# A change to a kernel

A Trainium2 kernel in raw Bass. Each change is traced through the code before it is run; then its result is given, and at the end why.

## The inputs

From the reference program:

~~~python
D_MODEL = 1024
BATCH = 1
SEQ = 256
DEPTH = 2
CONV_CH = D_MODEL // 2
CONV_WIDTH = 31
NSA_HEADS = 8
NSA_KV_HEADS = 2
HEAD_DIM = (D_MODEL // 2) // NSA_HEADS
CMP_BLOCK = 32
CMP_STRIDE = 16
CMP_HIDDEN = 256
SEL_BLOCK = 64
SEL_TOP_N = 16
WINDOW = 512
Q_BLOCK = 128
FORCE_SCORE = 1e4
SHORT_CONV_WIDTH = 3
MEM_LEN = 256
XA_HEADS = 4
XA_HEAD_DIM = D_MODEL // XA_HEADS
N_GROUPS = 4
EXPERTS_PER_GROUP = 8
N_EXPERTS = N_GROUPS * EXPERTS_PER_GROUP
EXPERT_HIDDEN = D_MODEL // 2
EXPERT_TOP_K = 2
DISPATCH_ROWS = 256
DN_ALPHA = (2 * DEPTH) ** 0.25
DN_BETA = (8 * DEPTH) ** -0.25
LN_EPS = 1e-5
NEG_INF = -1e30
KV_COLS = NSA_KV_HEADS * HEAD_DIM
EVEN_SPLIT_SIZES = (CONV_CH, CONV_CH, NSA_HEADS * HEAD_DIM, KV_COLS, KV_COLS, KV_COLS, KV_COLS, KV_COLS, KV_COLS, 3 * NSA_HEADS)
EVEN_IN_COLS = sum(EVEN_SPLIT_SIZES)
kernel_name = 'hybrid_conformer_nsa_shortconv_hmoe'
~~~

The reference program's inputs, by name, type and shape:

~~~text
x: float32 [1, 256, 1024]
mem: float32 [1, 256, 1024]
mem_wk: float32 [1024, 1024]
mem_wv: float32 [1024, 1024]
ev_w_in: float32 [1, 1024, 2328]
ev_conv_w: float32 [1, 31, 512]
ev_conv_b: float32 [1, 512]
ev_cnorm_g: float32 [1, 512]
ev_cnorm_b: float32 [1, 512]
ev_cmp_pe_k: float32 [1, 32, 64]
ev_cmp_w1_k: float32 [1, 2048, 256]
ev_cmp_w2_k: float32 [1, 256, 64]
ev_cmp_pe_v: float32 [1, 32, 64]
ev_cmp_w1_v: float32 [1, 2048, 256]
ev_cmp_w2_v: float32 [1, 256, 64]
ev_w_out: float32 [1, 1024, 1024]
od_w_in: float32 [1, 1024, 3072]
od_conv_w: float32 [1, 3, 1024]
od_w_out: float32 [1, 1024, 1024]
ln_mix_g: float32 [2, 1024]
ln_mix_b: float32 [2, 1024]
xa_wq: float32 [2, 1024, 1024]
xa_wo: float32 [2, 1024, 1024]
ln_xa_g: float32 [2, 1024]
ln_xa_b: float32 [2, 1024]
moe_wg: float32 [2, 1024, 4]
moe_bg: float32 [2, 4]
moe_we: float32 [2, 1024, 4, 8]
moe_be: float32 [2, 4, 8]
moe_w1: float32 [2, 32, 1024, 512]
moe_w3: float32 [2, 32, 1024, 512]
moe_w2: float32 [2, 32, 512, 1024]
ln_ffn_g: float32 [2, 1024]
ln_ffn_b: float32 [2, 1024]
~~~

## The kernel

This version passes the check below. Parts that the changes do not touch are left out, as marked.

~~~python
import math
from contextlib import ExitStack
import concourse.bass as bass
from concourse import mybir
F32 = mybir.dt.float32
BF16 = mybir.dt.bfloat16
U32 = mybir.dt.uint32
I32 = mybir.dt.int32
ACT = mybir.ActivationFunctionType
ALU = mybir.AluOpType
AX = mybir.AxisListType.X
P = 128
D = 1024
S = 256
TT = S // P
KC = D // P
DEPTH = 2
CONV_CH = D // 2
CC = CONV_CH // P
TAPS = 31
PAD = TAPS - 1
HEADS = 8
HD = (D // 2) // HEADS
CMP_STRIDE = 16
NCMP = (S - 32) // CMP_STRIDE + 1
XH = 4
NG = 4
EPG = 8
NE = NG * EPG
# ... lines 30 to 44 left out
class Steps:
    def __init__(self, eng, sem):
        self.eng, self.sem, self.n = eng, sem, 0
    def mark(self, ins):
        ins.then_inc(self.sem, 1)
        self.n += 1
        return self.n
    def wait(self, n=None):
        self.eng.wait_ge(self.sem, self.n if n is None else n)
    def do(self, ins):
        self.mark(ins)
        self.wait()
def program(nc, T, out):
    ctx = ExitStack()
    with ctx:
        def sb(name, shape, dt=F32):
            return ctx.enter_context(nc.sbuf_tensor(name, shape, dt))
        def sem(name):
            return ctx.enter_context(nc.semaphore(name))
# ... lines 64 to 74 left out
            return found
        qT, aT, kT, blocks = views("slot6", (CC, S), (CC, PAD + S), (2, 2 * S), (2, 16, 2, 16))
        prob, probT = views("slot7", (2, 2, 2 * S), (2, 2, TT, S))
        x = sb("x", [P, TT, D])
        xT = sb("xT", [P, KC, S])
        memT, oT = views("slot8", (KC, S), (KC, S))
        qxT = memT
        mem_kT = sb("mem_kT", [P, KC, S])
# ... lines 83 to 88 stand in the diff
        pcT = sb("pcT", [16, 2, S])
        k_cmpT = sb("k_cmpT", [P, 2, 16])
        v_cmp = sb("v_cmp", [16, 2, HD])
        ghidT = sb("ghidT", [P, 2, 64])
        w2c = sb("w2c", [P, 2, 2, HD])
        gates = sb("gates", [P, TT, 24])
        stat = sb("stat", [P, 64])
        scr = sb("scr", [P, 2, S])
        ident = sb("ident", [P, P])
# ... lines 98 to 102 left out
        causal16 = sb("causal16", [P, P], BF16)
        ident16 = sb("ident16", [P, P], BF16)
# ... lines 105 to 113 left out
        cw = sb("cw", [P, TAPS * CC])
# ... lines 115 to 159 left out
        banks = [ctx.enter_context(nc.psum_tensor(f"bank{i}", [P, 512], F32)) for i in range(8)]
# ... lines 161 to 183 left out
        convt_ready = sem("convt_ready")
        a_out = sem("a_out")
        z_ready = sem("z_ready")
        blocks_ready = sem("blocks_ready")
        gelu_tanh = sem("gelu_tanh")
        gelu_out = sem("gelu_out")
        neg_max = sem("neg_max")
        prob_ready = sem("prob_ready")
        cmax = sem("cmax")
        cexp = sem("cexp")
        cprob = sem("cprob")
        od_c = sem("od_c")
        ln_stats = sem("ln_stats")
        ln_rstd = sem("ln_rstd")
        n_ready = sem("n_ready")
        row_scale = [sem(f"row_scale{t}") for t in range(TT)]
        bank_stats = sem("bank_stats")
        act_plain = [sem(f"act_plain{t}") for t in range(TT)]
        dve_plain = sem("dve_plain")
        out_ready = sem("out_ready")
        x_ready = [sem(f"x_ready{t}") for t in range(TT)]
        xT_half = sem("xT_half")
# ... lines 206 to 234 left out
        bank_of, fills, rotation = {}, [0] * 8, [0]
# ... lines 236 to 243 left out
        def claim(pe, key, bank=None):
            b = rotation[0] if bank is None else bank
            if bank is None:
                rotation[0] = (b + 1) % 8
            if fills[b]:
                pe.wait_ge(bank_drained[b], fills[b])
            fills[b] += 1
            bank_of[key] = (b, fills[b])
            return banks[b]
        def filled(ins, key):
            ins.then_inc(bank_filled[bank_of[key][0]], 1)
        def wait_filled(eng, key):
            b, n = bank_of[key]
            eng.wait_ge(bank_filled[b], n)
            return banks[b]
        def drained(ins, key):
            ins.then_inc(bank_drained[bank_of[key][0]], 1)
        def wait_drained(eng, key):
            b, n = bank_of[key]
            eng.wait_ge(bank_drained[b], n)
# ... lines 264 to 270 left out
        def _(sp):
# ... lines 272 to 302 left out
            sp.dma_start(gb[:, :, :], T["mem"][0].rearrange("(t p) d -> p t d", p=P)).then_inc(mem_loaded, 16)
            load_cols("q", T["ev_w_in"][0], 1024)
            sp.dma_start(rows1[0:TAPS * CC, :], T["ev_conv_w"][0].rearrange("j (c p) -> (j c) p", p=P)).then_inc(rows_loaded, 16)
            for c, n in ((C_CB, "ev_conv_b"), (C_CG, "ev_cnorm_g"), (C_CN, "ev_cnorm_b")):
                sp.dma_start(rows2[c:c + CC, :], T[n][0].rearrange("(c p) -> c p", p=P)).then_inc(rows_loaded, 16)
# ... lines 308 to 376 left out
        def _(pe):
            mm = nc.tensor.matmul
# ... lines 379 to 469 left out
            for j in range(2):
                ps = claim(pe, ("q", j))
                for c in range(2):
                    ins = by_weight(None, "q", (2 * j + c) * P, xT, ps[:, c * S:(c + 1) * S], 512)
                filled(ins, ("q", j))
# ... lines 475 to 479 left out
            ps = claim(pe, ("z",))
            for b in range(2):
                for k in range(KC):
                    ins = mm(ps[:, b * S:(b + 1) * S], wkv[:, k, b * P:(b + 1) * P], xT[:, k, :], start=(k == 0), stop=(k == KC - 1))
            filled(ins, ("z",))
            ps = claim(pe, ("k",))
            for b, (w, c0) in enumerate(((wkv, 2 * P), (wkw, 0))):
                for k in range(KC):
                    ins = mm(ps[:, b * S:(b + 1) * S], w[:, k, c0:c0 + P], xT[:, k, :], start=(k == 0), stop=(k == KC - 1))
            filled(ins, ("k",))
            for t in range(TT):
                ps = claim(pe, ("v", t))
                for k in range(KC):
                    mm(ps[:, 0:P], xT[:, k, t * P:(t + 1) * P], wkv[:, k, 3 * P:4 * P], start=(k == 0), stop=(k == KC - 1))
                for k in range(KC):
                    ins = mm(ps[:, P:P + 152], xT[:, k, t * P:(t + 1) * P], wkw[:, k, P:280], start=(k == 0), stop=(k == KC - 1))
                filled(ins, ("v", t))
            signal_release("kv", ("v", TT - 1))
            release(pe.nop(), "kw")
            wait_xT(("mem",))
            for j in range(4):
# ... lines 501 to 503 left out
                ps = claim(pe, ("mk", j))
                for c in range(2):
                    ins = by_weight(None, wkey, ((2 * j + c) % 4) * P, memT, ps[:, c * S:(c + 1) * S], 512)
                filled(ins, ("mk", j))
                if j % 2:
                    signal_release(wkey, ("mk", j))
                if j == 2:
                    pe.wait_ge(consts_ready, 2)
                    ps = claim(pe, ("cmean",))
                    for c in range(CC):
                        pe.wait_ge(conv_ready, c + 1)
                        ins = mm(ps[:, 0:S], onesc[:, :], oT[:, c, :], start=(c == 0), stop=(c == CC - 1))
                    filled(ins, ("cmean",))
            ps = claim(pe, ("cvar",))
            for c in range(CC):
                pe.wait_ge(sq_ready, c + 1)
                ins = mm(ps[:, 0:S], onesc[:, :], aT[:, c, PAD:PAD + S], start=(c == 0), stop=(c == CC - 1))
            filled(ins, ("cvar",))
            pe.wait_ge(blocks_ready, 4)
            ps = claim(pe, ("ch",))
            for b in range(2):
                wait_loaded(pe, f"c{b}")
            for j in range(16):
                for b in range(2):
                    w = slot(f"c{b}").rearrange("p (j n) -> p j n", j=16)
                    ins = mm(ps[b * 32:(b + 1) * 32, 0:S], blocks[:, b, j, :, :].rearrange("p g n -> p (g n)"), w[:, j, :],
                             start=(j == 0), stop=(j == 15))
# ... lines 531 to 578 stand in the diff
                for k in range(KC):
                    ins = mm(ps[:, :], memT[:, k, t * P:(t + 1) * P], w[:, k, :], start=(k == 0), stop=(k == KC - 1))
                filled(ins, ("mv", t, h))
            wait_loaded(pe, "mv0")
            memory_values(0, 0)
            pe.wait_ge(gelu_out, 1)
            ps = claim(pe, ("chT",))
            for c in range(2):
                ins = nc.tensor.transpose(ps[:, c * 64:(c + 1) * 64], ghid[:, c * P:(c + 1) * P], ident[0:64, 0:64])
            filled(ins, ("chT",))
# ... lines 589 to 592 left out
            ps = claim(pe, ("c2",))
            for g in range(2):
                for h in range(2):
                    for r in range(2):
                        mm(ps[r * HD:(r + 1) * HD, g * 16:g * 16 + NCMP], w2c[:, 0, h, :],
                           ghidT[:, h, g * 16:g * 16 + NCMP], start=(h == 0), stop=(h == 1))
            for g in range(2):
                for h in range(2):
                    ins = mm(ps[0:NCMP, 64 + g * HD:64 + (g + 1) * HD], ghidT[:, h, 32 + g * 16:32 + g * 16 + NCMP],
                             w2c[:, 1, h, :], start=(h == 0), stop=(h == 1))
            filled(ins, ("c2",))
# ... lines 604 to 608 left out
            for r in range(2):
                ps = claim(pe, ("sc", r))
                rr = slice(r * HD, (r + 1) * HD)
                for t in range(TT):
                    for c in range(CC):
                        ins = mm(ps[:, (t * CC + c) * 16:(t * CC + c) * 16 + NCMP], qT[rr, c, t * P:(t + 1) * P],
                                 k_cmpT[rr, c // 2, 0:NCMP], start=True, stop=True)
                filled(ins, ("sc", r))
# ... lines 617 to 634 stand in the diff
            for L in range(DEPTH):
                if L == 1:
                    for h in range(2):
                        for part in "chb":
                            wait_loaded(pe, f"od_{part}{h}")
                        for c in range(4):
                            ps = claim(pe, ("odc", 4 * h + c))
                            by_weight(("n", 2) if h == 0 and c == 0 else None, f"od_c{h}", c * P, xT, ps[:, 0:S], 512)
                            filled(by_weight(None, f"od_h{h}", c * P, xT, ps[:, S:2 * S], 512), ("odc", 4 * h + c))
                            ps = claim(pe, ("odb", 4 * h + c))
                            filled(by_weight(None, f"od_b{h}", c * P, xT, ps[:, 0:S], 512), ("odb", 4 * h + c))
# ... lines 646 to 652 left out
                for j in range(4):
# ... lines 654 to 656 left out
                    ps = claim(pe, ("xq", L, j))
                    for c in range(2):
                        ins = by_weight(("n", 3 * L) if j + c == 0 else None, wkey, ((2 * j + c) % 4) * P, xT, ps[:, c * S:(c + 1) * S], 512)
                    filled(ins, ("xq", L, j))
# ... lines 661 to 664 left out
                        wait_drained(pe, ("mk", j))
                        wait_drained(pe, ("mv", j % 2, j // 2))
                def xscores(h):
                    wait_drained(pe, ("xq", L, h))
                    ps = claim(pe, ("xs", L, h))
                    for t in range(TT):
                        for c in range(2):
                            ins = mm(ps[:, t * S:(t + 1) * S], qxT[:, 2 * h + c, t * P:(t + 1) * P],
# ... lines 673 to 679 stand in the diff
                            ins = nc.tensor.transpose(ps[:, (2 * m + t) * P:(2 * m + t + 1) * P],
                                                      prob[:, h % 2, t, m * P:(m + 1) * P], ident[:, :])
                    filled(ins, ("xp", L, h))
                def xweigh(h):
                    wait_drained(pe, ("xp", L, h))
                    ps = claim(pe, ("xo", L, h))
                    for c in range(2):
                        for m in range(2):
                            ins = mm(ps[:, c * S:(c + 1) * S], mem_v[:, m, (2 * h + c) * P:(2 * h + c + 1) * P],
                                     probT[:, h % 2, 0, m, :], start=(m == 0), stop=(m == 1))
                    filled(ins, ("xo", L, h))
                xscores(0)
                for h in range(XH):
                    if h + 1 < XH:
# ... lines 694 to 697 left out
                xweigh(XH - 1)
                for h in range(XH):
# ... lines 700 to 702 left out
                def logits(t):
                    ps = claim(pe, ("lg", L, t))
                    for h, ks in HALVES:
                        wait_drained(pe, (("n", 3 * L + 1), t, h))
                        for k in ks:
                            ins = mm(ps[:, 0:NG + NE], xT[:, k, t * P:(t + 1) * P], wr[:, L, k, :], start=(k == 4), stop=(k == 3))
                    filled(ins, ("lg", L, t))
# ... lines 710 to 712 left out
                acc = [claim(pe, ("f", 3 * L + 2, q), bank=q) for q in range(Q)]
                for t in range(TT):
                    pe.wait_ge(x_ready[t], 3 * L + 2)
                def start_sum(q):
                    n = D // Q
                    mm(acc[q][:, :], residual[:, :], x[:, :, q * n:(q + 1) * n], start=True, stop=False, skip_group_check=True)
                start_sum(0)
                start_sum(1)
                rotation[0] = 4
                ps = claim(pe, ("pos", L))
                pe.wait_ge(bank_drained[7], fills[7])
                pe.wait_ge(mask_ready, TT * (L + 1))
                mm(ps[:, 0:NE], tri[:, :], mask[:, 0, :], start=True, stop=True)
                mm(ps[:, NE:2 * NE], tri[:, :], mask[:, 1, :], start=True, stop=False)
                filled(mm(ps[:, NE:2 * NE], ones[:, :], mask[:, 0, :], start=False, stop=True), ("pos", L))
                bX, b1, _, bY = banks[4:8]
                for t in range(TT):
                    ins = mm(bY[0:NE, 0:ROUNDS], mask[:, t, :], ones[:, 0:ROUNDS], start=(t == 0), stop=(t == TT - 1))
# ... lines 731 to 735 left out
                rotation[0] = 4
                qs = [slice(q * CAP, (q + 1) * CAP) for q in range(Q)]
                def gather_tile(d, t):
                    w = D // Q
                    for q in range(Q):
                        ins = mm(bX[qs[q], 0:w], d[:, t, :], x[:, t, q * w:(q + 1) * w], start=(t == 0), stop=(t == TT - 1))
# ... lines 742 to 778 left out
                mm(bY[0:1, 64 + NE:64 + 2 * NE], units_of[:, :], tri[0:NE, 0:NE], start=True, stop=True).then_inc(first_ready, 1)
# ... lines 780 to 826 left out
        def gain_bias(st, v, i, t):
# ... lines 828 to 831 left out
            nc.vector.tensor_tensor(x[:, t, :], x[:, t, :], gb[:, 1, :], ALU.add).then_inc(x_ready[t], 1)
        def row_rstd(v, i, t, groups):
            nc.vector.bn_aggr(out=mv[:, t, :], in_=bn[:, t, 0:groups, :].rearrange("p a b -> p (a b)")).then_inc(ln_stats, 1)
        def to_xT(st, v, i, t):
# ... lines 836 to 839 left out
            drained(ins, (("n", i), t, 1))
        def norm_dve(st, v, i, between=None, behind=None):
            if i == 0:
                v.wait_ge(small_loaded, 16 * 12)
            def stats(t, h):
# ... lines 845 to 849 left out
                drained(nc.vector.scalar_tensor_tensor(out=xx, in0=xx, scalar=ALPHA, in1=ps[:, :], op0=ALU.mult, op1=ALU.add), key)
# ... lines 851 to 880 left out
        def moe_norm_dve(st, v, i):
# ... lines 882 to 898 left out
            if i < LAST:
                v.wait_ge(row_scale[1], L + 1)
                for q in range(2):
# ... lines 902 to 905 left out
                    v.sem_inc(bank_drained[bank_of[("f", i, q)][0]], 1)
# ... lines 907 to 910 left out
            else:
                v.wait_ge(gb_loaded, 32 * (i + 1))
                for t in range(TT):
                    for h in range(2):
# ... lines 915 to 917 left out
                        nc.vector.tensor_tensor(x[:, t, hh], x[:, t, hh], gb[:, 1, hh], ALU.add).then_inc(out_ready, 1)
        def moe_norm_act(a, i):
# ... lines 920 to 931 left out
            if i < LAST:
                a.wait_ge(act_plain[1], Q // 2 * (L + 1))
                for q in (2, 3):
                    a.sem_inc(bank_drained[bank_of[("f", i, q)][0]], 1)
        def norm_act(a, i):
            for t in range(TT):
# ... lines 938 to 941 left out
                drained(ins, (("n", i), t, 0))
        @block.vector
        def _(v):
            st = Steps(v, dve_step)
            tt, ts, stt, cp = nc.vector.tensor_tensor, nc.vector.tensor_scalar, nc.vector.scalar_tensor_tensor, nc.vector.tensor_copy
# ... lines 947 to 952 left out
            for t in range(TT):
                for h in range(2):
                    if h:
                        ps = wait_filled(v, (("x",), t, h))
                        drained(cp(xT[:, 4 * h:4 * h + 4, t * P:(t + 1) * P], ps[:, :].rearrange("p (k s) -> p k s", k=4)), (("x",), t, h))
            for c in range(CC):
                v.wait_ge(sig_ready, c + 1)
                ps = banks[bank_of[("a", c)][0]]
                drained(stt(out=aT[:, c, PAD:PAD + S], in0=scr[:, c % 2, :], scalar=1.0, in1=ps[:, 0:S], op0=ALU.add, op1=ALU.mult), ("a", c))
            ps = wait_filled(v, ("cols",))
            ts(cw[:, 0:TAPS * CC], ps[:, 0:TAPS * CC], 0.5, None, ALU.mult)
            drained(cp(cols[:, :], ps[:, P:P + C_ALL]), ("cols",))
            wait_drained(v, ("cols",))
            for t in range(TT):
                ps = wait_filled(v, (("mem",), t, 1))
                drained(cp(memT[:, 4:8, t * P:(t + 1) * P], ps[:, :].rearrange("p (k s) -> p k s", k=4)), (("mem",), t, 1))
# ... lines 969 to 978 left out
            for k in range(TAPS):
                for c in range(CC):
# ... lines 981 to 985 left out
                    st.wait(base + (k - 1) * CC + c + 1)
# ... lines 987 to 997 left out
            for c in range(CC):
                ins = tt(oT[:, c, :], oT[:, c, :], ps[:, 0:S], ALU.subtract)
                if c < CC - 1:
                    st.mark(ins)
            drained(ins, ("cmean",))
            wait_drained(v, ("cmean",))
            for c in range(CC):
                tt(aT[:, c, PAD:PAD + S], oT[:, c, :], oT[:, c, :], ALU.mult).then_inc(sq_ready, 1)
            wait_drained(v, ("cvar",))
            st.do(nc.vector.reciprocal(scr[:, 1, :], scr[:, 0, :]))
            for c in range(CC):
                st.mark(tt(oT[:, c, :], oT[:, c, :], scr[:, 1, :], ALU.mult))
            st.wait()
            for c in range(CC):
                ts(oT[:, c, :], oT[:, c, :], cols[:, C_CG + c:C_CG + c + 1], cols[:, C_CN + c:C_CN + c + 1],
                   ALU.mult, ALU.add).then_inc(convn_ready, 1)
            for c in range(CC):
                v.wait_ge(convt_ready, c + 1)
                st.mark(stt(out=oT[:, c, :], in0=aT[:, c, PAD:PAD + S], scalar=1.0, in1=oT[:, c, :], op0=ALU.add, op1=ALU.mult))
            st.wait()
            for c in range(CC):
                ts(oT[:, c, :], oT[:, c, :], 0.5, None, ALU.mult).then_inc(a_out, 1)
            ps = wait_filled(v, ("ch",))
            hv, hh, gt = ps[0:64, 0:S], ghid, gtmp
            st.do(cp(hh, hv))
            st.do(tt(gt, hh, hh, ALU.mult))
            st.do(ts(gt, gt, GELU_A, 1.0, ALU.mult, ALU.add))
            drained(tt(gt, gt, hh, ALU.mult), ("ch",))
# ... lines 1026 to 1029 left out
            st.do(ts(gates[:, :, :], gates[:, :, :], 0.5, 0.5, ALU.mult, ALU.add))
            st.wait(zeros_set)
            v.wait_ge(consts_ready, 2)
            gv = gates[:, :, :].rearrange("p t (h b) -> p t h b", b=3)
            for r in range(2):
                ps = wait_filled(v, ("sc", r))
                for t in range(TT):
                    sv = ps[:, t * 64:(t + 1) * 64].rearrange("p (c n) -> p c n", n=16)[:, :, 0:NCMP]
                    pv = pc[:, t, :, :].rearrange("p (c r) n -> p r c n", r=2)[:, r, :, 0:NCMP]
                    ins = tt(pv, sv, cbias[:, t, 0:NCMP].unsqueeze(1).to_broadcast([P, CC, NCMP]), ALU.add)
                    if t == 0:
                        st.mark(ins)
                drained(ins, ("sc", r))
                wait_drained(v, ("sc", r))
            pcv = pc[:, :, :, 0:NCMP]
            mx = stat[:, 0:16].rearrange("p (t h) -> p t h", t=TT)
            sm = stat[:, 16:32].rearrange("p (t h) -> p t h", t=TT)
            st.do(nc.vector.tensor_reduce(mx, pcv, AX, ALU.max))
            for t in range(TT):
                ins = tt(pc[:, t, :, 0:NCMP], pc[:, t, :, 0:NCMP], mx[:, t, :].unsqueeze(2).to_broadcast([P, HEADS, NCMP]), ALU.subtract)
                if t == 0:
                    st.mark(ins)
            ins.then_inc(cmax, 1)
            v.wait_ge(cexp, 1)
            st.do(nc.vector.tensor_reduce(sm, pcv, AX, ALU.add))
            st.do(nc.vector.reciprocal(sm, sm))
            st.do(tt(sm, sm, gv[:, :, :, 0], ALU.mult))
            for t in range(TT):
                w = pc[:, t, :, 0:NCMP]
                st.do(tt(w, w, sm[:, t, :].unsqueeze(2).to_broadcast([P, HEADS, NCMP]), ALU.mult))
                ins = tt(w, w, cmask[:, t, 0:NCMP].unsqueeze(1).to_broadcast([P, HEADS, NCMP]), ALU.mult)
# ... lines 1061 to 1093 stand in the diff
                    for c in range(KC):
                        pch = wait_filled(v, ("odc", c))
                        v.wait_ge(od_c, c + 1)
                        ub = aT[:, c % 2, PAD - 2:PAD + S]
                        st.do(tt(aT[:, c % 2, PAD:PAD + S], scr[:, c % 2, :], pch[:, S:2 * S], ALU.mult))
                        w = [cols[:, C_OD + 8 * k + c:C_OD + 8 * k + c + 1] for k in range(3)]
                        drained(ts(u[:, :], ub[:, 2:2 + S], w[2], None, ALU.mult), ("odc", c))
                        wait_drained(v, ("odc", c))
                        for k in (1, 0):
                            st.do(stt(out=u[:, :], in0=ub[:, k:k + S], scalar=w[k], in1=u[:, :], op0=ALU.mult, op1=ALU.add))
                        ps = wait_filled(v, ("odb", c))
                        drained(tt(oT[:, c, :], u[:, :], ps[:, 0:S], ALU.mult), ("odb", c))
                norm_dve(st, v, 3 * L)
                def x_in(h):
                    ps = wait_filled(v, ("xs", L, h))
                    o = 32 + 8 * (h % 2)
                    nc.vector.tensor_reduce(stat[:, o:o + 2], ps[:, :].rearrange("p (t k) -> p t k", t=2), AX, ALU.max, negate=True).then_inc(neg_max, 1)
                def x_out(h):
                    o = 32 + 8 * (h % 2)
                    wait_drained(v, ("xs", L, h))
                    s2 = stat[:, o + 2:o + 4]
                    st.do(nc.vector.reciprocal(s2, s2))
                    pv = prob[:, h % 2, :, 0:S]
                    tt(pv, pv, s2.unsqueeze(2).to_broadcast([P, 2, S]), ALU.mult).then_inc(prob_ready, 1)
                x_in(0)
                for h in range(XH):
                    x_out(h)
                    if h + 1 < XH:
                        x_in(h + 1)
                    ps = wait_filled(v, ("xp", L, h))
                    drained(cp(probT[:, h % 2, 0, :, :], ps[:, :].rearrange("p (m s) -> p m s", m=2)), ("xp", L, h))
                fam = families[L]
                def group_logits(t):
# ... lines 1127 to 1129 left out
                    st.do(tt(g8[:, t, 0:NG], ps[:, 0:NG], rbias[:, L, 0:NG], ALU.add))
                    drained(tt(lg[:, t, :, :], ps[:, NG:NG + NE].rearrange("p (g e) -> p g e", g=NG),
                               rbias[:, L, NG:NG + NE].rearrange("p (g e) -> p g e", g=NG), ALU.add), ("lg", L, t))
                    st.do(nc.vector.max(top[:, t, 0, :], g8[:, t, :]))
                    st.do(nc.vector.max_index(topi[:, t, 0, :], top[:, t, 0, :], g8[:, t, :]))
                def one_group(t):
                    st.do(cp(topf[:, t, 0, 0:1], topi[:, t, 0, 0:1]))
                    st.do(ts(other[:, t, :], iota[:, 0:NG], topf[:, t, 0, 0:1], NEG, ALU.not_equal, ALU.mult))
                    wait_drained(v, ("lg", L, t))
                    st.do(tt(lg[:, t, :, :], lg[:, t, :, :], other[:, t, :].unsqueeze(2).to_broadcast([P, NG, EPG]), ALU.add))
                def two_experts(t):
                    every = lg[:, t, :, :].rearrange("p g e -> p (g e)")
                    st.do(nc.vector.max(top[:, t, 1, :], every))
                    st.do(nc.vector.max_index(topi[:, t, 1, :], top[:, t, 1, :], every))
                    st.do(cp(topf[:, t, 1, 0:2], topi[:, t, 1, 0:2]))
                    st.do(tt(e01[:, t, :, :], iota[:, 0:NE].unsqueeze(1).to_broadcast([P, 2, NE]),
                             topf[:, t, 1, 0:2].unsqueeze(2).to_broadcast([P, 2, NE]), ALU.is_equal))
                    tt(mask[:, t, :], e01[:, t, 0, :], e01[:, t, 1, :], ALU.add).then_inc(mask_ready, 1)
# ... lines 1148 to 1153 left out
                tt(rs[:, 2, :], top[:, :, 1, 1], top[:, :, 1, 0], ALU.subtract).then_inc(eexp_in, 1)
                def column(t_, e):
                    return t_[:, :, bass.ds(e, 1)] if not isinstance(e, int) else t_[:, :, e:e + 1]
                def build(e, r):
                    at_ = slice(1, 1 + CAP) if isinstance(r, int) else bass.ds(r * CAP + 1, CAP)
                    tt(disp, iota[:, at_].unsqueeze(1).to_broadcast([P, TT, CAP]),
                       column(place, e).to_broadcast([P, TT, CAP]), ALU.is_equal).then_inc(fam.disp_built, 1)
                def weight(e):
                    tt(dispg, disp.unsqueeze(2).to_broadcast([P, TT, Q, CAP]),
                       column(gate, e).unsqueeze(3).to_broadcast([P, TT, Q, CAP]), ALU.mult).then_inc(fam.disp_gated, 1)
                def take(fam, xg):
                    nc.vector.transpose(xg, banks[4][:, 0:S].rearrange("p (q k) -> p k q", k=KC)).then_inc(fam.gathered, 1)
                def silu_in(fam):
                    stt(out=glu, in0=th, scalar=1.0, in1=banks[5][0:P // 2, 0:S], op0=ALU.add, op1=ALU.mult).then_inc(fam.glu_done, 1)
# ... lines 1168 to 1182 left out
                pv = ps[:, 0:2 * NE].rearrange("p (t e) -> p t e", t=TT)
                v.wait_ge(mask_ready, TT * (L + 1))
                drained(stt(out=place[:, :, :], in0=pv, scalar=1.0, in1=mask[:, :, :], op0=ALU.add, op1=ALU.mult), ("pos", L))
# ... lines 1186 to 1189 left out
                nc.vector.tensor_reduce(units_of[:, :], beyond[:, :], AX, ALU.add).then_inc(units_of_ready, 1)
                v.wait_ge(first_ready, L + 1)
                cp(units[0:1, L, :, 0:NE], banks[7][0:1, 64:64 + 2 * NE].rearrange("p (f e) -> p f e", f=2)).then_inc(units_ready, 1)
# ... lines 1193 to 1230 left out
        def _(a):
            st = Steps(a, act_step)
            act, cp = nc.scalar.activation, nc.scalar.copy
            for t in range(TT):
                ps = wait_filled(a, (("x",), t, 0))
                drained(cp(xT[:, 0:4, t * P:(t + 1) * P], ps[:, :].rearrange("p (k s) -> p k s", k=4)), (("x",), t, 0))
            for c in range(CC):
# ... lines 1238 to 1241 left out
            for t in range(TT):
                ps = wait_filled(a, (("mem",), t, 0))
                drained(cp(memT[:, 0:4, t * P:(t + 1) * P], ps[:, :].rearrange("p (k s) -> p k s", k=4)), (("mem",), t, 0))
            a.wait_ge(consts_ready, 2)
            cp(causal16[:, :], causal[:, :])
            cp(ident16[:, :], ident[:, :]).then_inc(masks16_ready, 1)
            for j in range(2):
                ps = wait_filled(a, ("q", j))
                drained(nc.scalar.mul(qT[:, 2 * j:2 * j + 2, :], ps[:, :].rearrange("p (c s) -> p c s", c=2), HD ** -0.5), ("q", j))
            ps = wait_filled(a, ("z",))
            zp = ps[:, :].rearrange("p (b s) -> p b s", b=2)
            for g in range(2):
                gg = slice(g * HD, (g + 1) * HD)
                cp(z[0:HD, :, g, :], zp[gg, :, :]).then_inc(z_ready, 1)
                cp(z[HD:P, :, g, 0:S - 1], zp[gg, :, 1:S]).then_inc(z_ready, 1)
            ps = wait_filled(a, ("k",))
            a.wait_ge(z_ready, 4)
            a.sem_inc(bank_drained[bank_of[("z",)][0]], 1)
            for g in range(2):
                for r_ in range(2):
                    ins = cp(kT[r_ * HD:(r_ + 1) * HD, g, :], ps[g * HD:(g + 1) * HD, :])
            drained(ins, ("k",))
            for t in range(TT):
                ps = wait_filled(a, ("v", t))
                cp(v_sb[:, t, :, :], ps[:, 0:2 * P].rearrange("p (b n) -> p b n", b=2))
                ins = act(gates[:, t, :], ps[:, 2 * P:2 * P + 24], ACT.Tanh, scale=0.5)
                drained(ins, ("v", t))
            for j in range(4):
                ps = wait_filled(a, ("mk", j))
                drained(nc.scalar.mul(mem_kT[:, 2 * j:2 * j + 2, :], ps[:, :].rearrange("p (c s) -> p c s", c=2), (D // XH) ** -0.5), ("mk", j))
            ps = wait_filled(a, ("cvar",))
            drained(act(scr[:, 0, :], ps[:, 0:S], ACT.Sqrt, bias=eps[:, :]), ("cvar",))
            for c in range(CC):
                a.wait_ge(convn_ready, c + 1)
# ... lines 1276 to 1294 stand in the diff
            evac_mv(0, 0)
            ps = wait_filled(a, ("chT",))
            drained(cp(ghidT[:, :, :], ps[:, 0:P].rearrange("p (c n) -> p c n", c=2)), ("chT",))
            evac_mv(1, 0)
            ps = wait_filled(a, ("c2",))
            nc.scalar.mul(k_cmpT[:, :, 0:NCMP], ps[:, 0:32].rearrange("p (g n) -> p g n", g=2)[:, :, 0:NCMP], 0.5)
            drained(nc.scalar.mul(v_cmp[0:NCMP, :, :], ps[0:NCMP, 64:64 + 2 * HD].rearrange("p (g n) -> p g n", g=2), 0.5), ("c2",))
# ... lines 1302 to 1319 stand in the diff
                if L == 1:
                    for c in range(KC):
                        ps = wait_filled(a, ("odc", c))
                        if c >= 2:
                            wait_drained(a, ("odc", c - 2))
                        cp(scr[:, c % 2, :], ps[:, 0:S]).then_inc(od_c, 1)
                if L == 0:
                    a.wait_ge(small_loaded, 16 * 12)
                norm_act(a, 3 * L)
                for j in range(4):
                    ps = wait_filled(a, ("xq", L, j))
# ... lines 1331 to 1337 stand in the diff
                    act(prob[:, h % 2, 0, 0:S], ps[:, 0:S], ACT.Exp, bias=stat[:, o:o + 1], accum_out=stat[:, o + 2:o + 3])
                    drained(act(prob[:, h % 2, 1, 0:S], ps[:, S:2 * S], ACT.Exp, bias=stat[:, o + 1:o + 2], accum_out=stat[:, o + 3:o + 4]), ("xs", L, h))
                def evac_xo(h):
                    ps = wait_filled(a, ("xo", L, h))
                    drained(cp(oT[:, 2 * h:2 * h + 2, :], ps[:, :].rearrange("p (c s) -> p c s", c=2)), ("xo", L, h))
                xexps(0)
                for h in range(XH):
                    if h + 1 < XH:
# ... lines 1346 to 1348 left out
                evac_xo(XH - 1)
                norm_act(a, 3 * L + 1)
                a.wait_ge(gexp_in, L + 1)
                for t in range(TT):
                    ins = act(esum[:, t, :], g8[:, t, 0:NG], ACT.Exp, bias=rs[:, 0, t:t + 1], accum_out=rs[:, 1, t:t + 1])
                    if t == 0:
                        st.mark(ins)
                ins.then_inc(gexp, 1)
                a.wait_ge(eexp_in, L + 1)
                act(rs[:, 3, :], rs[:, 2, :], ACT.Exp).then_inc(eexp, 1)
                def first_half(fam, n1):
                    a.wait_ge(fam.hid_done, n1)
                    act(th, banks[5][0:P // 2, 0:S], ACT.Tanh, scale=0.5).then_inc(fam.tanh_done, 1)
                def second_half(fam, n1, cb, yy):
                    a.wait_ge(fam.comb_done, n1)
                    cp(cb, banks[7][:, S:2 * S]).then_inc(fam.comb_ready, 1)
                    a.wait_ge(fam.y_done, n1)
                    cp(yy, banks[7][:, 0:D // Q]).then_inc(fam.y_ready, 1)
# ... lines 1367 to 1383 left out
        def _(g):
            st = Steps(g, pool_step)
            ms, sel = nc.gpsimd.memset, nc.gpsimd.affine_select
            st.do(ms(ident[:, :], 0.0))
            sel(out=ident[:, :], in_=ident[:, :], compare_op=ALU.not_equal, fill=1.0, base=0,
                pattern=[[-1, P]], channel_multiplier=1).then_inc(consts_ready, 1)
            g.wait_ge(consts_ready, 1)
            st.do(nc.gpsimd.tensor_scalar(residual[:, :], ident[:, :], ALPHA, None, ALU.mult))
# ... lines 1392 to 1399 left out
            for m in range(2):
                for s, n in enumerate(("ln_mix", "ln_xa", "ln_ffn")):
                    dst = lngT[:, :, m, :].rearrange("p (l s) k -> p s l k", s=3)[:, s, :, :]
                    g.dma_start(dst, T[f"{n}_{'gb'[m]}"].rearrange("l (p k) -> p l k", k=KC)).then_inc(small_loaded, 16)
            g.dma_start(rbias[:, :, 0:NG], T["moe_bg"].unsqueeze(0).to_broadcast([P, DEPTH, NG])).then_inc(bias_loaded, 16)
            g.dma_start(rbias[:, :, NG:NG + NE], T["moe_be"].rearrange("l g e -> l (g e)").unsqueeze(0).to_broadcast([P, DEPTH, NE])).then_inc(bias_loaded, 16)
# ... lines 1406 to 1416 left out
            st.do(ms(cbias[:, :, :], 0.0))
# ... lines 1418 to 1422 left out
            def load_gb(i):
                n = ("ln_mix", "ln_xa", "ln_ffn")[i % 3]
                for m in range(2):
                    g.dma_start(gb[:, m, :], T[f"{n}_{'gb'[m]}"][i // 3:i // 3 + 1, :].to_broadcast([P, D])).then_inc(gb_loaded, 16)
            def norm(i):
                for t in range(TT):
                    g.wait_ge(ln_stats, 2 * i + t + 1)
                    st.do(nc.gpsimd.tensor_scalar(vare[:, t, :], mv[:, t, 1:2], EPS, None, ALU.add))
# ... lines 1431 to 1436 stand in the diff
                if i + 1 < LN_COUNT:
                    for t in range(TT):
                        g.wait_ge(x_ready[t], i + 1)
                    load_gb(i + 1)
_OUTS = [((1, S, D), "float32")]
def kernel(**inputs):
    import numpy as _np
# ... lines 1444 to 1457 left out
~~~

## The check

Each version is built for the chip and then run in the instruction-level simulator with its race detector on. The run must end, and the outputs must be finite and agree with the reference within bounds. A version can fail by a data race, a semaphore race, a deadlock, NaN or inf, wrong values, a read of memory that it has not written, or a refusal by the build. The simulator fills memory that was never written with NaN and refuses most reads of bytes that still belong to an earlier tile.

## Change 1, to the kernel above

~~~diff
--- before.py
+++ after.py
@@ -83,6 +83,7 @@
         mem_v = sb("mem_v", [P, TT, D])
         gb = sb("gb", [P, 2, D])
         v_sb = sb("v_sb", [P, TT, 2, P])
+        weights = (prob, gb[:, :, :].rearrange("p r (t n) -> p r t n", t=2))
         z = prob[:, 0:1, :, :].rearrange("p o a (b s) -> p (o a) b s", b=2)
         ghid, gtmp = probT[0:64, 0, 0, 0, :], probT[0:64, 0, 0, 1, :]
         pc = sb("pc", [P, TT, HEADS, 16])
@@ -531,48 +532,55 @@
             filled(ins, ("ch",))
             signal_release("c0", ("ch",))
             release(pe.nop(), "c1")
-            def scores(h):
-                c, r = h // 2, h % 2
-                rr = slice(r * HD, (r + 1) * HD)
-                kk = kT[rr, c // 2, :].rearrange("p (b k) -> p b k", b=2)
-                for t in range(TT):
-                    n = (t + 1) * P
-                    ps = claim(pe, ("s", h, t))
-                    mm(ps[:, 0:2 * n], qT[rr, c, t * P:(t + 1) * P], kk[:, :, 0:n], start=True, stop=False)
+            SCORES, TURNED, MIXED = (0, 1, 2), (3, 4, 5, 6), 7
+            def scores(c):
+                rows = [slice(r * HD, (r + 1) * HD) for r in range(2)]
+                keys = [kT[rows[r], c // 2, :].rearrange("p (b k) -> p b k", b=2) for r in range(2)]
+                ps = claim(pe, ("s", c, 0), bank=SCORES[0])
+                for r in range(2):
+                    mm(ps[:, r * S:(r + 1) * S], qT[rows[r], c, 0:P], keys[r][:, :, 0:P], start=True, stop=False)
+                    ins = mm(ps[:, r * S:(r + 1) * S], ident16[:, :], causal16[:, :].unsqueeze(1).to_broadcast([P, 2, P]),
+                             start=False, stop=True)
+                filled(ins, ("s", c, 0))
+                pss = [claim(pe, ("s", c, 1 + r), bank=SCORES[1 + r]) for r in range(2)]
+                for r in range(2):
+                    mm(pss[r][:, :], qT[rows[r], c, P:S], keys[r][:, :, :], start=True, stop=False)
+                for r in range(2):
+                    late = pss[r][:, :].rearrange("p (b k) -> p b k", b=2)[:, :, P:S]
+                    filled(mm(late, ident16[:, :], causal16[:, :].unsqueeze(1).to_broadcast([P, 2, P]), start=False, stop=True),
+                           ("s", c, 1 + r))
+            def attend(c):
+                ps = [claim(pe, ("pT", c, i), bank=TURNED[i]) for i in range(4)]
+                pb = weights[c % 2]
+                pe.wait_ge(prob_ready, 2 * c + 1)
+                for r in range(2):
                     for b in range(2):
-                        o = b * n + t * P
-                        ins = mm(ps[:, o:o + P], ident16[:, :], causal16[:, :], start=False, stop=(b == 1))
-                    filled(ins, ("s", h, t))
-            def attend(h):
-                c, r = h // 2, h % 2
+                        nc.tensor.transpose(ps[r][:, b * P:(b + 1) * P], pb[:, r, 0, b * P:(b + 1) * P], ident[:, :])
+                    for t in range(TT):
+                        ins = nc.tensor.transpose(ps[r][0:16, (2 + t) * P:(3 + t) * P], pc[:, t, 2 * c + r, :], ident[:, :])
+                    filled(ins, ("pT", c, r))
+                pe.wait_ge(prob_ready, 2 * c + 2)
+                for r in range(2):
+                    for b in range(2):
+                        for kt in range(2):
+                            ins = nc.tensor.transpose(ps[2 + r][:, (2 * b + kt) * P:(2 * b + kt + 1) * P],
+                                                      pb[:, r, 1, b * S + kt * P:b * S + (kt + 1) * P], ident[:, :])
+                    filled(ins, ("pT", c, 2 + r))
+            def weigh(c):
                 g = c // 2
-                pT = claim(pe, ("pT", h, 0))
-                pU = claim(pe, ("pT", h, 1))
-                pe.wait_ge(prob_ready, 2 * h + 1)
+                gg = slice(g * HD, (g + 1) * HD)
+                ps = claim(pe, ("o", c), bank=MIXED)
+                po = [ps[r * HD:(r + 1) * HD, 0:S] for r in range(2)]
+                for i in range(4):
+                    wait_drained(pe, ("pT", c, i))
                 for b in range(2):
-                    nc.tensor.transpose(pT[:, b * P:(b + 1) * P], prob[:, h % 2, 0, b * P:(b + 1) * P], ident[:, :])
-                for t in range(TT):
-                    ins = nc.tensor.transpose(pT[0:16, (2 + t) * P:(3 + t) * P], pc[:, t, h, :], ident[:, :])
-                filled(ins, ("pT", h, 0))
-                pe.wait_ge(prob_ready, 2 * h + 2)
-                for b in range(2):
-                    for kt in range(2):
-                        ins = nc.tensor.transpose(pU[:, (2 * b + kt) * P:(2 * b + kt + 1) * P],
-                                                  prob[:, h % 2, 1, b * S + kt * P:b * S + (kt + 1) * P], ident[:, :])
-                filled(ins, ("pT", h, 1))
-            def weigh(h):
-                c, r = h // 2, h % 2
-                g = c // 2
-                ps = claim(pe, ("o", c)) if r == 0 else banks[bank_of[("o", c)][0]]
-                po = ps[r * HD:(r + 1) * HD, 0:S]
-                wait_drained(pe, ("pT", h, 0))
-                wait_drained(pe, ("pT", h, 1))
-                for b in range(2):
-                    mm(po, v_sb[:, 0, b, g * HD:(g + 1) * HD], probT[:, h % 2, b, 0, :], start=(b == 0), stop=False)
-                    mm(po[:, P:S], v_sb[:, 1, b, g * HD:(g + 1) * HD], probT[:, h % 2, b, 1, P:S], start=False, stop=False)
-                ins = mm(po, v_cmp[0:NCMP, g, :], pcT[0:NCMP, h % 2, :], start=False, stop=True)
-                if r == 1:
-                    filled(ins, ("o", c))
+                    for r in range(2):
+                        mm(po[r], v_sb[:, 0, b, gg], probT[:, r, b, 0, :], start=(b == 0), stop=False)
+                    for r in range(2):
+                        mm(po[r][:, P:S], v_sb[:, 1, b, gg], probT[:, r, b, 1, P:S], start=False, stop=False)
+                for r in range(2):
+                    ins = mm(po[r], v_cmp[0:NCMP, g, :], pcT[0:NCMP, r, :], start=False, stop=True)
+                filled(ins, ("o", c))
             def memory_values(t, h):
                 w = slot(f"mv{h}").rearrange("p (k n) -> p k n", k=KC)
                 ps = claim(pe, ("mv", t, h))
@@ -617,18 +625,20 @@
             wait_drained(pe, ("k",))
             pe.wait_ge(masks16_ready, 1)
             scores(0)
+            rotation[0] = 3
             memory_values(1, 1)
             signal_release("mv1", ("mv", 1, 1))
             for t in range(TT):
                 wait_drained(pe, ("v", t))
             pe.wait_ge(cprob, 1)
-            for h in range(HEADS):
-                if h + 1 < HEADS:
-                    scores(h + 1)
-                attend(h)
-                if h > 0:
-                    weigh(h - 1)
-            weigh(HEADS - 1)
+            for c in range(CC):
+                if c + 1 < CC:
+                    scores(c + 1)
+                if c > 0:
+                    weigh(c - 1)
+                attend(c)
+            weigh(CC - 1)
+            rotation[0] = 0
             pe.wait_ge(a_out, CC)
             for c in range(CC):
                 wait_drained(pe, ("o", c))
@@ -673,7 +683,7 @@
                                      mem_kT[:, 2 * h + c, :], start=(c == 0), stop=(c == 1))
                     filled(ins, ("xs", L, h))
                 def xattend(h):
-                    pe.wait_ge(prob_ready, 2 * HEADS + L * XH + h + 1)
+                    pe.wait_ge(prob_ready, 2 * CC + L * XH + h + 1)
                     ps = claim(pe, ("xp", L, h))
                     for m in range(2):
                         for t in range(TT):
@@ -1061,33 +1071,38 @@
                 if t == 0:
                     st.mark(ins)
             ins.then_inc(cprob, 1)
-            def soft_in(h, t):
+            def soft_in(c):
+                o = 32 + 16 * (c % 2)
+                ps = wait_filled(v, ("s", c, 0))
+                nc.vector.tensor_reduce(stat[:, o:o + 4], ps[:, :].rearrange("p (n k) -> p n k", n=4), AX, ALU.max, negate=True).then_inc(neg_max, 1)
+                for r in range(2):
+                    ps = wait_filled(v, ("s", c, 1 + r))
+                    nc.vector.tensor_reduce(stat[:, o + 8 + 2 * r:o + 10 + 2 * r], ps[:, :].rearrange("p (b k) -> p b k", b=2),
+                                            AX, ALU.max, negate=True).then_inc(neg_max, 1)
+            def soft_out(c, t):
                 n = (t + 1) * P
-                ps = wait_filled(v, ("s", h, t))
-                sv = ps[:, 0:2 * n].rearrange("p (b k) -> p b k", b=2)
-                o = 32 + 8 * (h % 2) + 4 * t
-                nc.vector.tensor_reduce(stat[:, o:o + 2], sv, AX, ALU.max, negate=True).then_inc(neg_max, 1)
-            def soft_out(h, t):
-                n = (t + 1) * P
-                o = 32 + 8 * (h % 2) + 4 * t
-                wait_drained(v, ("s", h, t))
-                s2 = stat[:, o + 2:o + 4]
+                o = 32 + 16 * (c % 2) + 8 * t
+                if t == 0:
+                    wait_drained(v, ("s", c, 0))
+                else:
+                    wait_drained(v, ("s", c, 1))
+                    wait_drained(v, ("s", c, 2))
+                s2 = stat[:, o + 4:o + 8]
                 st.do(nc.vector.reciprocal(s2, s2))
-                st.do(tt(s2, s2, gv[:, t, h, 1:3], ALU.mult))
-                pv = prob[:, h % 2, t, 0:2 * n].rearrange("p (b k) -> p b k", b=2)
-                tt(pv, pv, s2.unsqueeze(2).to_broadcast([P, 2, n]), ALU.mult).then_inc(prob_ready, 1)
-            def evac_pU(h):
-                ps = wait_filled(v, ("pT", h, 1))
-                drained(cp(probT[:, h % 2, :, :, P:S], ps[:, :].rearrange("p (b k q) -> p b k q", b=2, k=2)), ("pT", h, 1))
-            soft_in(0, 0)
-            soft_in(0, 1)
-            for h in range(HEADS):
-                soft_out(h, 0)
-                soft_out(h, 1)
-                if h + 1 < HEADS:
-                    soft_in(h + 1, 0)
-                    soft_in(h + 1, 1)
-                evac_pU(h)
+                s2 = s2.rearrange("p (r b) -> p r b", r=2)
+                st.do(tt(s2, s2, gv[:, t, 2 * c:2 * c + 2, 1:3], ALU.mult))
+                pv = weights[c % 2][:, :, t, 0:2 * n].rearrange("p r (b k) -> p r b k", b=2)
+                tt(pv, pv, s2.unsqueeze(3).to_broadcast([P, 2, 2, n]), ALU.mult).then_inc(prob_ready, 1)
+            def evac_pU(c):
+                ps = wait_filled(v, ("pT", c, 2))
+                drained(cp(probT[:, 0, :, :, P:S], ps[:, :].rearrange("p (b k q) -> p b k q", b=2, k=2)), ("pT", c, 2))
+            soft_in(0)
+            for c in range(CC):
+                soft_out(c, 0)
+                soft_out(c, 1)
+                if c + 1 < CC:
+                    soft_in(c + 1)
+                evac_pU(c)
             for L in range(DEPTH):
                 if L == 1:
                     st.do(nc.vector.memset(aT[:, 0:2, PAD - 2:PAD], 0.0))
@@ -1276,19 +1291,38 @@
                 act(aT[:, c, PAD:PAD + S], oT[:, c, :], ACT.Tanh, scale=0.5).then_inc(convt_ready, 1)
             wait_drained(a, ("ch",))
             act(gtmp, gtmp, ACT.Tanh, scale=GELU_B).then_inc(gelu_tanh, 1)
-            def exps(h, t):
-                n = (t + 1) * P
-                o = 32 + 8 * (h % 2) + 4 * t
-                a.wait_ge(neg_max, 2 * h + t + 1)
-                if h >= 2:
-                    wait_filled(a, ("pT", h - 2, t))
-                ps = banks[bank_of[("s", h, t)][0]]
-                act(prob[:, h % 2, t, 0:n], ps[:, 0:n], ACT.Exp, bias=stat[:, o:o + 1], accum_out=stat[:, o + 2:o + 3])
-                drained(act(prob[:, h % 2, t, n:2 * n], ps[:, n:2 * n], ACT.Exp, bias=stat[:, o + 1:o + 2], accum_out=stat[:, o + 3:o + 4]), ("s", h, t))
-            def evac_pT(h):
-                ps = wait_filled(a, ("pT", h, 0))
-                st.mark(cp(probT[:, h % 2, :, 0, 0:P], ps[:, 0:2 * P].rearrange("p (b q) -> p b q", b=2)))
-                drained(cp(pcT[:, h % 2, :], ps[0:16, 2 * P:4 * P]), ("pT", h, 0))
+            def exps(c):
+                o = 32 + 16 * (c % 2)
+                pb = weights[c % 2]
+                a.wait_ge(neg_max, 3 * c + 1)
+                if c >= 2:
+                    for i in range(4):
+                        wait_filled(a, ("pT", c - 2, i))
+                if c == 1:
+                    for t in range(TT):
+                        wait_filled(a, (("mem",), t, 1))
+                ps = banks[bank_of[("s", c, 0)][0]]
+                for r in range(2):
+                    for b in range(2):
+                        k = 2 * r + b
+                        ins = act(pb[:, r, 0, b * P:(b + 1) * P], ps[:, k * P:(k + 1) * P], ACT.Exp,
+                                  bias=stat[:, o + k:o + k + 1], accum_out=stat[:, o + 4 + k:o + 5 + k])
+                drained(ins, ("s", c, 0))
+                for r in range(2):
+                    a.wait_ge(neg_max, 3 * c + 2 + r)
+                    ps = banks[bank_of[("s", c, 1 + r)][0]]
+                    for b in range(2):
+                        k = 8 + 2 * r + b
+                        ins = act(pb[:, r, 1, b * S:(b + 1) * S], ps[:, b * S:(b + 1) * S], ACT.Exp,
+                                  bias=stat[:, o + k:o + k + 1], accum_out=stat[:, o + 4 + k:o + 5 + k])
+                    drained(ins, ("s", c, 1 + r))
+            def evac_pT(c):
+                for r in range(2):
+                    ps = wait_filled(a, ("pT", c, r))
+                    st.mark(cp(probT[:, r, :, 0, 0:P], ps[:, 0:2 * P].rearrange("p (b q) -> p b q", b=2)))
+                    drained(cp(pcT[:, r, :], ps[0:16, 2 * P:4 * P]), ("pT", c, r))
+                ps = wait_filled(a, ("pT", c, 3))
+                drained(cp(probT[:, 1, :, :, P:S], ps[:, :].rearrange("p (b k q) -> p b k q", b=2, k=2)), ("pT", c, 3))
             def evac_mv(t, h):
                 ps = wait_filled(a, ("mv", t, h))
                 drained(cp(mem_v[:, t, h * 512:(h + 1) * 512], ps[:, :]), ("mv", t, h))
@@ -1302,18 +1336,15 @@
             evac_mv(0, 1)
             a.wait_ge(cmax, 1)
             act(pc[:, :, :, 0:NCMP], pc[:, :, :, 0:NCMP], ACT.Exp).then_inc(cexp, 1)
-            exps(0, 0)
-            exps(0, 1)
+            exps(0)
             evac_mv(1, 1)
-            for h in range(HEADS):
-                if h + 1 < HEADS:
-                    exps(h + 1, 0)
-                    exps(h + 1, 1)
-                evac_pT(h)
-                if h % 2 == 0 and h >= 2:
-                    c = h // 2 - 1
-                    ps = wait_filled(a, ("o", c))
-                    drained(cp(oT[:, CC + c, :], ps[:, 0:S]), ("o", c))
+            for c in range(CC):
+                if c + 1 < CC:
+                    exps(c + 1)
+                if c > 0:
+                    ps = wait_filled(a, ("o", c - 1))
+                    drained(cp(oT[:, CC + c - 1, :], ps[:, 0:S]), ("o", c - 1))
+                evac_pT(c)
             ps = wait_filled(a, ("o", CC - 1))
             drained(cp(oT[:, 2 * CC - 1, :], ps[:, 0:S]), ("o", CC - 1))
             for L in range(DEPTH):
@@ -1331,7 +1362,7 @@
                     drained(cp(qxT[:, 2 * j:2 * j + 2, :], ps[:, :].rearrange("p (c s) -> p c s", c=2)), ("xq", L, j))
                 def xexps(h):
                     o = 32 + 8 * (h % 2)
-                    a.wait_ge(neg_max, 2 * HEADS + L * XH + h + 1)
+                    a.wait_ge(neg_max, 3 * CC + L * XH + h + 1)
                     if h >= 2:
                         wait_filled(a, ("xp", L, h - 2))
                     ps = banks[bank_of[("xs", L, h)][0]]
@@ -1431,6 +1462,8 @@
                     nc.gpsimd.tensor_tensor(rstd[:, t, :], vare[:, t, :], half[:, t:t + 1], ALU.pow).then_inc(ln_rstd, 1)
             wait_filled(g, (("mem",), 0, 1))
             wait_filled(g, (("mem",), 1, 1))
+            for i in range(4):
+                wait_filled(g, ("pT", CC - 1, i))
             load_gb(0)
             for i in range(LN_COUNT):
                 norm(i)
~~~

### Trace

1. The diff, hunk by hunk.
 - New name `weights = (prob, gb viewed as [P, 2, 2, 512])`.
 - PE `scores`, `attend` and `weigh` now run per head pair c, with fixed banks: scores 0-2, transposes 3-6, output 7.
 - PE driver: `rotation[0] = 3` after `scores(0)`, order scores(c+1), weigh(c-1), attend(c), then `rotation[0] = 0`.
 - `xattend` base becomes 2*CC.
 - DVE `soft_in`, `soft_out` and `evac_pU` run per pair, with new `stat` columns.
 - ACT `exps` and `evac_pT` run per pair, plus a new driver order.
 - `xexps` base becomes 3*CC.
 - Pool waits on `("pT", CC-1, i)` before `load_gb(0)`.

2. Shapes of the weights. `gb` has 2*1024 fp32 per partition. "p r (t n)" with t=2 gives [P,2,2,512], the same as `prob`. Each pair needs r, t and up to 2*256 columns, which fits exactly. No allocation is added.

3. Does `gb` hold live data when pair 1 writes it? SP loads `mem` there, and the PE transposes read it. ACT at c == 1 waits on `("mem", t, 1)` for both t, and those are the last transposes of each tile. The Trainium skill's tensor engine page says matmuls complete in program order, so the earlier halves have been read too. `load_gb(0)` overwrites `gb` after pair 3. Pool waits for all four pT(3,i) fills, and the transposes behind them follow `prob_ready` 7 and 8, hence the ACT and DVE writes. This closes both ends.

4. Reuse of the weights by pair parity. `exps(2)` writes `prob` after waiting on pT(0,0..3), and `exps(3)` writes `gb` after pT(1,0..3). `exps(0)` now also writes `prob[:, 1]`. `z` lies in `prob[:, 0:1]` and is consumed before `blocks_ready` 4, which the PE waits on before ch and therefore before `scores(0)`. ACT needs `neg_max` 1, which follows that fill. Later `xexps(0)` starts after the PE has passed the transposes of pair 2.

5. Score banks, c=0. Bank 0 takes r=0 at columns 0:256, its mask with stop, then r=1 at 256:512 and its mask. The second start clears the bank's bits only after the r=0 group is complete, and its data remains. Columns are [r0b0, r0b1, r1b0, r1b1], matching the n=4 reduce and k=2r+b in `exps`. Banks 1 and 2 hold r=0 and r=1 of t=1 with 512 columns each. Could two row tiles write one bank at once? In bank 0 a full 128-row mask matmul on those rows stands between them, and the adjacent 64-row matmuls of t=1 go to different banks. The strided `late` output has shape [P,2,128], equal to its broadcast operand.

6. `stat` columns. For c=0, maxima are at 32:36 and sums at 36:40; t=1 has 40:44 and 44:48. For c=1 the last column is 63, inside 64. `soft_out` reads o+4:o+8 with 8t included, so 36:40 and 44:48. The order (r,b) matches `gv[:, t, 2c:2c+2, 1:3]`. `soft_in(2)` overwrites 32.. after DVE has waited for the drains of s(0,*), so ACT's bias reads are over. The four-dimensional `tt` has the rank of the existing `dispg` multiply.

7. Counts. `neg_max` gains 3 per pair, 12 in all; waits are 3c+1, 3c+2, 3c+3, and the x part starts at 13 = 3*CC+1. `prob_ready` gains 2 per pair, 8 in all; `xattend` starts at 9. Each semaphore is raised by DVE alone. ACT reads bank 0 only after the DVE reduction of bank 0, and likewise for banks 1 and 2, so the two do not collide.

8. First claims. `scores(0)` takes banks 0-2 out of rotation, and `claim` waits for their recorded fills. The possible occupants (sc, ch, mv) are drained by DVE before `cmax` or by ACT before `exps(0)`, with no need of scores. mv(1,1) takes bank 3, drained by ACT after `exps(0)`; attend(0) waits for it. No cycle arises.

9. Steady state, c=1. PE: scores(2) needs s(1,*) drained by exps(1), which needs soft_in(1), which needs scores(1), issued earlier. weigh(0) needs pT(0,*) drained: 0, 1 and 3 by ACT's evac_pT(0), 2 by DVE's evac_pU(0), both before anything of pair 2. attend(1) needs `prob_ready` 3 and 4, issued before soft_in(2). ACT's exps(2) then needs scores(2), already queued ahead of weigh(0). Last trip: weigh(2) claims bank 7 after o(1), drained by ACT at c=2; weigh(3) needs o(2), drained before evac_pT(3). The chain ends.

10. `probT` and `pcT` have one pair's space. evac_pT(1) waits on pT(1,r), filled after weigh(0) in PE order, so the old operands have been read; evac_pU(1) has the same guard. weigh reads kt=0 at 0:256 (halves from kt=0 of both evacuations) and kt=1 only at P:S, which `evac_pU` or the pT(c,3) copy writes. The unwritten kt=1, 0:P is not read. `ghid` in probT is read by the chT transposes, earlier on the PE.

11. Output bank 7. Groups r=0 and r=1 are open together on partitions 0:64 and 64:128, which are disjoint quadrants. The PSUM page says `first_mm` clears only the quadrants written, so neither start clears the other's sums. The existing c2 code interleaves groups by partition the same way. The final fill is on the last matmul, and completion is in order.

12. After the loop `rotation[0] = 0`. Pair 3's scores are drained before its `prob_ready`, the pT banks before weigh(3), and o(c) by the printed waits. All eight banks are free, so a different starting bank changes only names; the later `claim` calls use `fills`. Lines 731 to 735 and parts of the MoE setup are left out, but `acc` claims banks 0-3 and `pos` claims 4 with waits, and bank 7 has its own.

13. Weighing. No fault follows from the printed lines. The riskiest access is the exponentials of pairs 1 and 3 in `gb`, closed by the mem fills before pair 1 and by Pool's four pT waits before `load_gb(0)`. The residual risk is a builder objection to the broadcast or strided mask matmul and the unseen users of banks 5 and 6. The forecast is a pass.

Verdict before the run: it passes the check (chance of passing: 84 in 100).

### Result

The version failed with a data race.

~~~text
PsumBankConflict: PSUM bank conflict (core 0): PE WRITE(bank0) and the earlier PE WRITE(bank0) both use PSUM bank 0, partitions 0-31, and nothing orders them: the earlier instruction is PE instruction #357 and engine PE is only synchronized with PE instructions through #356. PSUM collision: two Tensor Engine matmuls from different row tiles (stationary operands at SBUF partitions 0 and 64, tiling mode 64x128) write the same PSUM bank quadrant (partitions 0-127 and 0-127) without ordering. The PE array runs different row tiles of one tiling mode concurrently; on trn2 this is NRT error 1004 (PSUM_COLLISION) at 4 or more fp32 columns per matmul and silently wrong sums at 1-2 columns.
Prior Instruction I-1119 :  PE Matmult wait:S[bank_drained0]>=5 out=[dt.float32@bank0_set:[[512, 128], [1, 256]]] in=[dt.float32@slot6_set+2168:[[4216, 64], [256, 2], [1, 128]], dt.float32@slot6_set:[[4216, 64], [1, 128]]] start_tensor_calc=True stop_tensor_calc=False tile_size=(64, 128) tile_position=(0, 0) 
Current Instruction I-1121 :  PE Matmult out=[dt.float32@bank0_set+256:[[512, 128], [1, 256]]] in=[dt.float32@slot6_set+271992:[[4216, 64], [256, 2], [1, 128]], dt.float32@slot6_set+269824:[[4216, 64], [1, 128]]] start_tensor_calc=True stop_tensor_calc=False tile_size=(64, 128) tile_position=(64, 0) 
~~~

## Trying a fix

The message names two score matmuls of pair 0 in `scores`. #357, the earlier one, writes bank 0 columns 0:256 from SBUF partitions 0-63 (tile position (0, 0)); the current one writes columns 256:512 from partitions 64-127 (tile position (64, 0)). The fault comes from putting both heads' t=0 scores in `SCORES[0]`; previously each head and t claimed its own bank. Step 5 counted the mask matmul between them as a barrier, but in the check it supplies only queue order, and PE is synchronized only through #356. A repair can make PE wait for the r=0 work. A fourth score bank does not fit: scores, transposes and output would need nine. A semaphore on the r=0 mask keeps the layout. The printed t=1 scores use separate banks per r.

~~~diff
--- before.py
+++ after.py
@@ -184,4 +184,5 @@
         convn_ready = sem("convn_ready")
         convt_ready = sem("convt_ready")
+        half_scored = sem("half_scored")
         a_out = sem("a_out")
         z_ready = sem("z_ready")
@@ -539,7 +540,11 @@
                 ps = claim(pe, ("s", c, 0), bank=SCORES[0])
                 for r in range(2):
+                    if r == 1:
+                        pe.wait_ge(half_scored, c + 1)
                     mm(ps[:, r * S:(r + 1) * S], qT[rows[r], c, 0:P], keys[r][:, :, 0:P], start=True, stop=False)
                     ins = mm(ps[:, r * S:(r + 1) * S], ident16[:, :], causal16[:, :].unsqueeze(1).to_broadcast([P, 2, P]),
                              start=False, stop=True)
+                    if r == 0:
+                        ins.then_inc(half_scored, 1)
                 filled(ins, ("s", c, 0))
                 pss = [claim(pe, ("s", c, 1 + r), bank=SCORES[1 + r]) for r in range(2)]
~~~

The r=0 mask raises `half_scored` once per pair, and completion in program order makes it cover the score matmul before it. PE waits for `c + 1` before the r=1 matmul, so the two row tiles no longer overlap in bank 0. The increment precedes the wait in the same queue, so no cycle arises; bank counts are unchanged. One more semaphore is needed, and the totals are not all printed. A later race that this one hid is the larger risk, though none follows from the printed lines. Chance of passing: 85 in 100.

The patched version passed the check.

The pass confirms that waiting on `half_scored` removes the reported conflict and that the semaphore fits; the run was not on a chip. The patch cures the fault: two heads still share bank 0, and the r=1 scores start only when the r=0 mask matmul has completed. That gives up the queueing of the r=1 scores right behind the r=0 mask. The printed code shows no other place to mend.

## Why change 1 failed

The rule that decides the case is in the message and, by the Trainium skill's PSUM page, on the chip as well: two TensorE writes from different row tiles of one tiling mode may not meet in one bank and quadrant, and software must synchronise them. Separate columns do not help, since the hazard goes by bank and quadrant.

Before the change, `ps = claim(pe, ("s", h, t))` gave every head and t its own claim, so a bank passed to the other row tile only behind the drain wait in `claim`.

Harm on a chip is unclear: the collision was measured for writes from different row tiles of one tiling mode, while here a full-array matmul stands between the two, and this program was not run on a chip.

The trace in hindsight. Step 5 asked the right question and closed it wrongly: "In bank 0 a full 128-row mask matmul on those rows stands between them". It assumed, with no rule cited, that an intervening matmul in another tiling mode orders the two row tiles. A look for a semaphore wait between r=0 and r=1 in `scores(c)` would have found none.

Step 13's "No fault follows from the printed lines" is therefore false: both matmuls stand in the printed `scores(c)`. It left the collision out of its residual risks and named a builder objection to the mask operands, which did not occur. Step 8's list of earlier bank occupants rests partly on claims in omitted lines. The patched version passed with one wait added, so no second fault showed.

To carry over. When a change lets two matmuls from different row tiles of one tiling mode (here stationary operands at partitions 0 and 64) write the same PSUM bank and quadrant, look for a semaphore wait or an explicit drain that puts the second behind the first one's completion. Disjoint columns, or a full-array matmul between them, do not satisfy the check.
